# A change to a kernel

A Trainium2 kernel in raw Bass. Each change is traced through the code before it is run; then its result is given, and at the end why.

## The inputs

From the reference program:

~~~python
D_MODEL = 1024
BATCH = 1
SEQ = 256
DEPTH = 2
N_A_LAYERS = DEPTH // 2
N_B_LAYERS = DEPTH - N_A_LAYERS
S5_GROUP = 16
S5_GROUPS = D_MODEL // S5_GROUP
S5_STATE = 64
N_HEADS = 16
HEAD_DIM = D_MODEL // N_HEADS
MOBA_BLOCK = 256
MOBA_TOPK = 3
Q_CHUNK = 32
D_FF = 256 * ((8 * D_MODEL // 3 + 255) // 256)
EPS = 1e-6
NEG = -1e30
kernel_name = 'hybrid_s5_moba_macaron_yoco'
_drawn_inputs = setup_inputs
def setup_inputs(seed: int = 0) -> dict:
    key = jax.random.key(seed)
    ks = jax.random.split(key, 22)
    f32 = jnp.float32
    n_a, n_b = N_A_LAYERS, N_B_LAYERS
    G, P, GC = S5_GROUPS, S5_STATE, S5_GROUP
    def nrm(k, shape, scale):
        return jax.random.normal(k, shape, f32) * scale
    def gain(k, shape):
        return 1.0 + 0.02 * jax.random.normal(k, shape, f32)
    n_idx = jnp.arange(P, dtype=f32)
    return {
        'x': jax.random.normal(ks[0], (BATCH, SEQ, D_MODEL), f32),
        'ffn1_norm': gain(ks[1], (DEPTH, D_MODEL)),
        'ffn1_w_in': nrm(ks[2], (DEPTH, D_MODEL, 2 * D_FF), D_MODEL ** -0.5),
        'ffn1_w_out': nrm(ks[3], (DEPTH, D_FF, D_MODEL), D_FF ** -0.5),
        'mix_norm': gain(ks[4], (DEPTH, D_MODEL)),
        'ffn2_norm': gain(ks[5], (DEPTH, D_MODEL)),
        'ffn2_w_in': nrm(ks[6], (DEPTH, D_MODEL, 2 * D_FF), D_MODEL ** -0.5),
        'ffn2_w_out': nrm(ks[7], (DEPTH, D_FF, D_MODEL), D_FF ** -0.5),
        's5_a_re': -0.5 + 0.01 * jax.random.normal(ks[8], (n_a, G, P), f32),
        's5_a_im': math.pi * n_idx + 0.01 * jax.random.normal(ks[9], (n_a, G, P), f32),
        's5_b_re': nrm(ks[10], (n_a, G, P, GC), (2 * GC) ** -0.5),
        's5_b_im': nrm(ks[11], (n_a, G, P, GC), (2 * GC) ** -0.5),
        's5_c_re': nrm(ks[12], (n_a, G, GC, P), P ** -0.5),
        's5_c_im': nrm(ks[13], (n_a, G, GC, P), P ** -0.5),
        's5_d': nrm(ks[14], (n_a, D_MODEL), 1.0),
        's5_log_step': jax.random.uniform(ks[15], (n_a, G), f32, math.log(1e-3), math.log(1e-1)),
        's5_w_glu': nrm(ks[16], (n_a, D_MODEL, 2 * D_MODEL), D_MODEL ** -0.5),
        'kv_norm': gain(ks[17], (D_MODEL,)),
        'w_kv': nrm(ks[18], (D_MODEL, 2 * D_MODEL), D_MODEL ** -0.5),
        'w_q': nrm(ks[19], (n_b, D_MODEL, D_MODEL), D_MODEL ** -0.5),
        'w_o': nrm(ks[20], (n_b, D_MODEL, D_MODEL), D_MODEL ** -0.5),
        'final_norm': gain(ks[21], (D_MODEL,)),
    }
def setup_inputs(seed=0):
    import zlib
    import numpy as np
    out = dict(_drawn_inputs(seed))
    spreads = {}
    factors = {'ffn1_norm': 4.609,
     'mix_norm': 5.778,
     'ffn2_norm': 5.108,
     's5_a_re': 8.0,
     's5_b_re': 2.77,
     's5_b_im': 2.745,
     's5_c_re': 2.786,
     's5_c_im': 2.774,
     'kv_norm': 7.363,
     'final_norm': 2.751}
    for name, (base, spread) in spreads.items():
        noise = np.random.default_rng([zlib.crc32(name.encode()), seed]).standard_normal(out[name].shape)
        drawn = base * np.exp(spread * noise) if base else spread * noise
        out[name] = __import__('jax').numpy.asarray(drawn.astype(out[name].dtype))
    for name, factor in factors.items():
        out[name] = (out[name] * factor).astype(out[name].dtype)
    return out
~~~

## The kernel

This version passes the check below. Parts that the changes do not touch are left out, as marked.

~~~python
import math
from contextlib import ExitStack
import concourse.bass as bass
from concourse import mybir
ALU = mybir.AluOpType
ACT = mybir.ActivationFunctionType
F32 = mybir.dt.float32
F32R = mybir.dt.float32r
AX_X = mybir.AxisListType.X
P = 128
HP = P // 2
TOK = 256
TT = TOK // P
# ... lines 14 to 16 left out
FT = FF // P
HEADS = 16
HD = D // HEADS
PAIRS = HEADS // 2
SW = P + TOK
# ... lines 22 to 25 left out
STEP = 4
CH = TOK // STEP
NB = 512
HB = NB // 2
KU = 2
UW = KU * NB
RAW = 6
WS = 4
LEAD = 3
WARM = 13
SMALLS = 25
W2_SLOTS = 3
Z_SLOTS = 6
NEG = -1e30
ROUND = 1.5 * 2.0 ** 23
TWO_PI = (6.28125, 0.0019350051879882812, 2.0 * math.pi - 6.28125 - 0.0019350051879882812)
PI_LOW = 3.1415925
PHASES = [
    ("in", 11, DT, 0), ("out", 2, FT, None), ("glu", 4, DT, 0),
    ("in", 11, DT, 1), ("out", 2, FT, None),
    ("k", 2, DT, 0), ("v", 2, DT, 0), ("in", 11, DT, 1), ("out", 2, FT, None),
    ("q", 2, DT, 0), ("o", 2, DT, 1), ("in", 11, DT, 0), ("out", 2, FT, None),
]
# ... lines 49 to 54 stand in the diff
        self.n, self.name, self.blocks, self.kt, self.xbuf = n, name, blocks, kt, xbuf
        self.upb = kt // KU
        self.units = blocks * self.upb
def plan():
    out, unit, block, drained, acts, hid, sq, xt, xs, kq = [], 0, 0, 0, 0, 0, 0, 0, 0, 0
    for n, (name, blocks, kt, xbuf) in enumerate(PHASES):
        p = Phase(n, name, blocks, kt, xbuf)
        p.unit0, p.block0, p.hid0 = unit, block, hid
        p.drained0, p.kq0 = drained, kq
        p.acts0 = acts
        unit, block = unit + p.units, block + blocks
        if name in ("k", "q"):
            kq += TT * blocks
        else:
            drained += TT * blocks
        acts += TT * blocks if name in ("in", "glu") else 0
        hid += blocks if name == "in" else 0
        out.append(p)
    return out
def follow_ups(p, phases, b, j, chained=True):
    if p.n == 0 and b == 1:
        return [(p, 0, j - 2)] if j >= 2 else []
    if p.n == 0 and b == 2:
        return ([(p, 0, j + 2)] if j < 2 else []) + [(p, 1, j)]
# ... lines 79 to 84 stand in the diff
    blocks = [(p, b) for p in phases for b in range(p.blocks)]
    ctx = ExitStack()
    def sb(name, shape, dt=F32, where=None):
        return (where or ctx).enter_context(nc.sbuf_tensor(name, shape, dt))
    def sem(name):
        return ctx.enter_context(nc.semaphore(name))
    with ctx:
        raw = sb("raw", [P, RAW, UW])
        w_hi = sb("w_hi", [P, WS, UW], F32R)
        w_lo = sb("w_lo", [P, WS, UW], F32R)
        x0_hi = sb("x0_hi", [P, DT, TOK], F32R)
        x0_lo = sb("x0_lo", [P, DT, TOK], F32R)
        h = sb("h", [P, TT, D])
        prod = sb("prod", [P, 2, TT, HB])
        act_out = sb("act_out", [P, TT, HB])
        ident = sb("ident", [P, P])
        gains_skip = sb("gains_skip", [P, 8 * DT])
# ... lines 102 to 112 left out
        with ExitStack() as area:
            xt = sb("xt", [P, DT, TOK], F32, area)
        with ExitStack() as area:
# ... lines 116 to 121 left out
            u = sb("u", [P, DT, TOK], F32, area)
# ... lines 123 to 132 left out
        hid_hi = sb("hid_hi", [P, FT, TOK], F32R)
        hid_lo = sb("hid_lo", [P, FT, TOK], F32R)
# ... lines 135 to 140 left out
            c_early = sb("c_early", [P, 2, 2, PPT, STEP + 1, 32], F32, area)
            decay_even = sb("decay_even", [P, PPT, 2, CH], F32, area)
            skip_eye = sb("skip_eye", [P, DT, 32], F32, area)
            with ExitStack() as inner:
                tmp = sb("tmp", [P, 4, GP * S5_J], F32, inner)
            with ExitStack() as inner:
                c_late = sb("c_late", [P, 2, PPT, STEP + 1, 32], F32, inner)
                decay_odd = sb("decay_odd", [P, PPT, 2, CH], F32, inner)
        x1_hi = sb("x1_hi", [P, DT, TOK], F32R)
        x1_lo = sb("x1_lo", [P, DT, TOK], F32R)
        k_sb = sb("k_sb", [P, DT, TOK])
        v_sb = sb("v_sb", [P, TT, HEADS, HD + 1])
        q_sb = sb("q_sb", [P, DT, TOK])
        kq = sb("kq", [P, TT, NB])
        o_tok = sb("o_tok", [P, 2, TT, P])
        mn = sb("mn", [P, HEADS, TT])
        rsum = sb("rsum", [P, 2, 2 * TT])
# ... lines 158 to 163 stand in the diff
        LATE = (1, FINAL)
        SPLIT_IN_S5 = ((2, 0, 0), (2, 0, 1))
        def c_bd(d):
            return c_late if d % 3 == 2 else c_early[:, d % 3]
        def decay(d):
            return decay_odd if d % 2 else decay_even
        def w_blocks(d, cols):
# ... lines 171 to 176 stand in the diff
        def prep_bank(d):
            return 2 * d if d < 2 else TA
        def k_bank(d):
            return TB if d == 1 else TA
        def left(p, b):
            return WS if p.n in LATE and b == p.blocks - 1 else 0
        def bank(gb, tok):
            return 2 * ((gb + 1) % 2) + tok
        def halved(a):
            return a.rearrange("p (c x) -> p c x", c=2)
        landed = [sem(f"landed{i}") for i in range(RAW)]
        hi_done = sem("hi_done")
        lo_done = sem("lo_done")
        unit_used = sem("unit_used")
        tok0_done = sem("tok0_done")
        drained = sem("drained")
        kq_drained = sem("kq_drained")
        act_ready = sem("act_ready")
        hid_turned = sem("hid_turned")
        hid_hi_done = sem("hid_hi_done")
        hid_ready = sem("hid_ready")
# ... lines 198 to 281 left out
        def _(sp):
            def load(gu):
# ... lines 284 to 287 left out
                if gu == 0:
                    for i in range(KU):
                        cols = slice(NB * i, NB * i + NB)
# ... lines 291 to 310 left out
            for q in range(TT):
                for ready, cols in ((left_ready, slice(0, NB)), (right_ready, slice(NB, D))):
# ... lines 313 to 316 left out
        def _(pool):
            pool.memset(ident[:, :], 0.0).then_inc(pool_step, 1)
            pool.memset(mhalf[:, :], -0.5).then_inc(consts, 1)
            pool.wait_ge(pool_step, 1)
            pool.affine_select(out=ident[:, :], in_=ident[:, :], compare_op=ALU.not_equal, fill=1.0,
# ... lines 322 to 331 left out
            pool.tensor_tensor(eye[:, :], ident[:, 0:32], ident[:, 32:64], ALU.add)\
                .then_inc(pool_step, 1)
            for n in range(2, PPT):
                pool.wait_ge(pool_step, 3 + n)
                pool.tensor_tensor(eye[:, :], eye[:, :], ident[:, 32 * n:32 * n + 32], ALU.add)\
# ... lines 337 to 359 left out
            def cmul(o_r, o_i, a_r, a_i, b_r, b_i, t1, t2):
                tt(t1, a_r, b_r, ALU.mult)
                tt(t2, a_i, b_i, ALU.mult)
                tt(o_r, t1, t2, ALU.subtract)
# ... lines 364 to 406 left out
            made["half"], made["turn"] = steps[0], cur
# ... lines 408 to 421 left out
            tt(s(T1), s(T1), s(T2), ALU.subtract)
# ... lines 423 to 429 left out
            last = STEP - 1
            tt(t(2), w2[:, 0, 1], wide(FR), ALU.mult)
            tt(t(3), w2[:, 1, 1], wide(FI), ALU.mult)
            tt(w2[:, 0, last], t(2), t(3), ALU.subtract)
            tt(t(2), w2[:, 0, 1], wide(NFI), ALU.mult)
            tt(t(3), w2[:, 1, 1], wide(FR), ALU.mult)
            tt(w2[:, 1, last], t(2), t(3), ALU.subtract)
# ... lines 437 to 443 left out
            def mask_w(d):
                for g in range(2):
                    cols = slice(S5_J * g, S5_J * g + S5_J)
# ... lines 447 to 462 left out
            pool.wait_ge(unit_used, phases[1].unit0 + phases[1].units - WS)
# ... lines 464 to 476 left out
            pool.wait_ge(unit_used, phases[8].unit0 + phases[8].units)
            for q0, c0, w in ((0, 0, P), (P, P, TOK)):
# ... lines 479 to 481 left out
            for q0, c0, w in ((0, 0, P), (P, P, TOK)):
# ... lines 483 to 495 left out
        def _(act):
            act.dma_start(gains_skip[:, :], io["gains_skip"]).then_inc(par_in, 16)
            act.wait_ge(consts, 1)
            act.activation(act_out[:, 0, 0:TT], mhalf[:, :], ACT.Copy).then_inc(warm, 1)
            act.dma_start(sm[:, 0:3, :].rearrange("p n g -> p (n g)"), io["a_step"]).then_inc(s5_a_in, 16)
            tally = {"sq": 2 * TT}
            def split(gu):
# ... lines 503 to 507 left out
                act.activation(w_hi[:, gu % WS, :], raw[:, gu % RAW, :], ACT.Copy)\
                   .then_inc(hi_done, 1)
            def block_done(p, b, q):
                if q == 0:
                    act.wait_ge(tok0_done, p.block0 + b + 1)
                else:
                    act.wait_ge(unit_used, p.unit0 + (b + 1) * p.upb)
            def gate(p, b):
                for q in range(TT):
                    block_done(p, b, q)
                    if b == 0 and q == 0 and p.name == "in":
                        act.wait_ge(rs_ready, NORM[p.n])
                    if p.block0 + b > 0:
                        act.wait_ge(drained, p.drained0 + TT * (b - 1) + q + 1)
                    act.wait_ge(sq_done, tally["sq"])
                    if p.name == "in":
                        act.activation(act_out[:, q, :], ps[:, bank(p.block0 + b, q), 0:HB],
                                       ACT.Silu, scale=rs[:, q:q + 1]).then_inc(act_ready, 1)
                    else:
                        act.activation(act_out[:, q, :], ps[:, bank(p.block0 + b, q), HB:NB],
                                       ACT.Sigmoid).then_inc(act_ready, 1)
# ... lines 529 to 536 stand in the diff
                    act.wait_ge(sq_done, tally["sq"])
                    tally["sq"] += 1
                    act.activation(act_out[:, q, :] if w == HB else
                                   act_out[:, :, :].rearrange("p q x -> p (q x)"),
                                   h[:, q, w * b:w * b + w], ACT.Square,
                                   accum_out=ss[:, q, b:b + 1]).then_inc(sq_done, 1)
            def high_x(n, c):
                act.wait_ge(h_turned, turned[n, c] + 1)
                for gain, buf in X_OF[n]:
                    for i in range(2):
                        d = 2 * c + i
                        act.activation(x_hi[buf][:, d, :],
                                       ps[:, TA + turned[n, c] % 2, i * TOK:i * TOK + TOK],
                                       ACT.Copy, scale=gains[:, gain, d:d + 1]).then_inc(x_hi_done, 1)
            def drain_kq(p, b):
                if b == 0:
                    act.wait_ge(rs_ready, NORM[p.n])
                for q in range(TT):
                    block_done(p, b, q)
                    if p.kq0 or b:
                        act.wait_ge(kq_turned, p.kq0 + TT * b)
                    act.activation(kq[:, q, :], ps[:, bank(p.block0 + b, q), :], ACT.Copy,
                                   scale=rs[:, q:q + 1]).then_inc(kq_drained, 1)
# ... lines 560 to 567 stand in the diff
                if p.name in ("out", "o") and j == 0:
                    squares(p, b, NB)
                if p.n in (4, 8, 10) and j == 1:
                    for c in (2 * b, 2 * b + 1):
                        high_x(p.n, c)
                if p.name in ("k", "q") and j == 0:
                    drain_kq(p, b)
            def dense(n, chained=True):
                p = phases[n]
                for b in range(p.blocks):
# ... lines 578 to 583 stand in the diff
                            input_squares()
                        if n == 0 and b == 1 and j == 1:
                            s5_angles()
                        if n == 1 and b == 1 and 3 <= j < 3 + len(early_masks):
                            early_masks[j - 3]()
            def input_squares():
                act.wait_ge(warm, 1)
                for q in range(TT):
                    act.wait_ge(h_in[q], 16)
                    for c in range(2):
                        if q or c:
                            act.wait_ge(sq_done, 2 * q + c)
                        act.activation(act_out[:, :, :].rearrange("p q x -> p (q x)"),
                                       h[:, q, NB * c:NB * c + NB], ACT.Square,
                                       accum_out=ss[:, q, c:c + 1]).then_inc(sq_done, 1)
            def half_c(d, g):
                if d == 0 and g == 0:
# ... lines 601 to 603 left out
                cols = slice(S5_J * g, S5_J * g + S5_J)
                act.activation(c_bd(d)[:, :, :, :, cols].rearrange("p r g t j -> p r (g t) j"),
                               cp[:, :, PPT * d:PPT * d + PPT, :, :]
                               .rearrange("p r g t j -> p r (g t) j"),
                               ACT.Copy, scale=half[:, g:g + 1]).then_inc(c_ready, 1)
# ... lines 609 to 614 left out
            def split_first(i):
                cols = slice(NB * i, NB * i + NB)
                act.wait_ge(first_in[i], 16)
                act.activation(w_hi[:, 0, cols], raw[:, 0, cols], ACT.Copy)\
                   .then_inc(hi_done if i == KU - 1 else high_first, 1)
            act.wait_ge(par_in, 16)
            for d in range(DT):
                if d % 2 == 0:
                    act.wait_ge(x_in[d // 2], 16)
                act.activation(x_hi[0][:, d, :], xt[:, d, :], ACT.Copy, scale=gains[:, 0, d:d + 1])\
# ... lines 625 to 635 left out
            for i in range(LEAD):
                split(phases[2].unit0 + i)
            def input_tile(d):
                act.wait_ge(hn_turned, d // 2 + 1)
                act.activation(u[:, d, :].rearrange("p (s c) -> p s c", c=CH),
                               ps[:, HN_BANK[d // 2], d % 2 * TOK:d % 2 * TOK + TOK]
                               .rearrange("p (c s) -> p s c", s=STEP),
                               ACT.Copy, scale=gains[:, 1, d:d + 1]).then_inc(u_ready, 1)
            def prep_copy(d):
# ... lines 645 to 647 left out
                for g in range(2):
                    cols = slice(HP * g, HP * g + HP)
                    act.activation(w2_t[:, d % W2_SLOTS, :, :, cols].rearrange("p r s x -> p (r s) x"),
                                   ps[:, prep_bank(d) + g, :].rearrange("p (a x) -> p a x", x=HP),
                                   ACT.Copy).then_inc(prep_copied, 1)
            def k_copy(d):
                act.wait_ge(k_done, d + 1)
                act.activation(k_t[:, d, :, :].rearrange("p s x -> p (s x)"), ps[:, k_bank(d), 0:P],
                               ACT.Copy).then_inc(k_copied, 1)
            def mask_w(d):
                act.wait_ge(prep_done, d - 1)
                act.wait_ge(k_done, d - 1)
                for g in range(2):
                    cols = slice(S5_J * g, S5_J * g + S5_J)
                    act.activation(w_blocks(d, cols), w_columns(d), ACT.Copy, scale=half[:, g:g + 1])\
# ... lines 663 to 667 left out
            def gelu(d):
# ... lines 669 to 671 left out
                act.activation(z_place(d).rearrange("p (c s) -> p c s", s=STEP),
                               ps[:, 4 + d % 2, 0:TOK].rearrange("p (s c) -> p c s", c=CH),
                               ACT.Gelu_apprx_tanh).then_inc(z_ready, 1)
                act.wait_ge(z_ready, d + 1)
                act.activation(x_hi[0][:, d, :], z_place(d), ACT.Copy).then_inc(x_hi_done, 1)
# ... lines 677 to 694 left out
            for n, b, j in SPLIT_IN_S5:
                split(phases[n].unit0 + j + LEAD)
# ... lines 697 to 702 left out
            def exps(i):
                if i >= 2:
                    act.wait_ge(t_done, i - 1)
                for g in range(2):
                    for q, a, w in ((0, 0, P), (1, P, TOK)):
# ... lines 708 to 710 left out
            def pt_copy(i):
# ... lines 712 to 714 left out
                for g in range(2):
                    act.activation(pt[:, i % 2, g, :], ps[:, 2 + g, 0:SW], ACT.Copy)\
                       .then_inc(pt_ready, 1)
            def high_o(i):
                act.wait_ge(o_turned, i + 1)
                act.activation(x_hi[1][:, i, :], ps[:, 5, 0:TOK], ACT.Copy).then_inc(x_hi_done, 1)
            exps(0)
            drain_kq(phases[9], 1)
# ... lines 723 to 733 left out
            for q in range(TT):
                act.wait_ge(end_scaled, q + 1)
                act.wait_ge(end_rs, q + 1)
                act.activation(fin[:, q, 0:NB], fin[:, q, 0:NB], ACT.Copy, scale=rs[:, q:q + 1])\
                   .then_inc(left_ready, 1)
        @block.vector
        def _(dve):
# ... lines 741 to 745 left out
            def split(gu):
# ... lines 747 to 749 left out
                dve.tensor_tensor(w_lo[:, gu % WS, :], raw[:, gu % RAW, :],
                                  w_hi[:, gu % WS, :].bitcast(F32), ALU.subtract)\
# ... lines 752 to 757 left out
            def low_x(src, dst, d, gain=None):
                tally["x"] += 1
                dve.wait_ge(x_hi_done, tally["x"])
                if gain is None:
                    ins = dve.tensor_tensor(dst[1][:, d, :], src, dst[0][:, d, :].bitcast(F32),
                                            ALU.subtract)
                else:
                    ins = dve.scalar_tensor_tensor(dst[1][:, d, :], src, gains[:, gain, d:d + 1],
                                                   dst[0][:, d, :].bitcast(F32),
                                                   ALU.mult, ALU.subtract)
                ins.then_inc(x_ready, 1)
            def low_turned(n, c):
                dve.wait_ge(x_hi_done, tally["x"] + 2 * len(X_OF[n]))
                for gain, buf in X_OF[n]:
                    for i in range(2):
                        low_x(ps[:, TA + turned[n, c] % 2, i * TOK:i * TOK + TOK],
                              (x_hi[buf], x_lo[buf]), 2 * c + i, gain)
            def gated(p, b):
                for q in range(TT):
# ... lines 777 to 786 stand in the diff
                        cols = slice(HB * b, HB * b + HB)
                        link(dve.tensor_tensor(prod[:, 0, q, :], ps[:, bank(gb, q), 0:HB],
                                               act_out[:, q, :], ALU.mult))
                        dve.tensor_tensor(h[:, q, cols], h[:, q, cols], prod[:, 0, q, :], ALU.add)\
                           .then_inc(drained, 1)
# ... lines 792 to 801 stand in the diff
                    cols = slice(NB * b, NB * b + NB)
                    dve.scalar_tensor_tensor(h[:, q, cols], ps[:, bank(p.block0 + b, q), :],
                                             0.5 if p.name == "out" else 1.0, h[:, q, cols],
                                             ALU.mult, ALU.add).then_inc(drained, 1)
            def values(p, b):
                if b == 0:
                    dve.wait_ge(rs_ready, NORM[p.n])
                for q in range(TT):
                    block_done(p, b, q)
                    dve.tensor_scalar(v_sb[:, q, HEADS // 2 * b:HEADS // 2 * (b + 1), 0:HD],
                                      ps[:, bank(p.block0 + b, q), :]
                                      .rearrange("p (n x) -> p n x", x=HD),
                                      rs[:, q:q + 1], None, ALU.mult).then_inc(drained, 1)
            def turned_kq(p, b):
                for c in range(2):
                    t = p.kq0 + 2 * b + c
                    d = 4 * b + 2 * c
                    dve.wait_ge(kq_turned, t + 1)
                    dst = (k_sb if p.name == "k" else q_sb)[:, d:d + 2, :]
                    dve.tensor_scalar(dst.rearrange("p f x -> p (f x)"), ps[:, KT + c, :],
                                      1.0 if p.name == "k" else HD ** -0.5, None, ALU.mult)\
                       .then_inc(kq_ready, 1)
# ... lines 824 to 831 stand in the diff
                    residual(p, b)
                if p.n in (4, 8, 10) and j == 1:
                    for c in (2 * b, 2 * b + 1):
                        low_turned(p.n, c)
                if p.name == "v" and j == 0:
                    values(p, b)
                if p.name in ("k", "q") and j == 1:
                    turned_kq(p, b)
            def score_banks(i):
                return (0, 1) if i % 2 else (6, 7)
            def bias_min(i):
                dve.wait_ge(s_done, i + 1)
                dve.wait_ge(ds_ready, 2 * i + 2)
                if i >= 2:
                    dve.wait_ge(exp_done, 4 * (i - 1))
                for g in range(2):
                    n = 2 * i + g
                    for q, a, w in ((0, 0, P), (1, P, TOK)):
                        dve.tensor_tensor_reduce(out=sc[:, i % 2, g, a:a + w],
                                                 in0=ps[:, score_banks(i)[g], a:a + w],
                                                 in1=ds[:, n, a:a + w], scale=-1.0, scalar=3.0e38,
                                                 op0=ALU.add, op1=ALU.min,
                                                 accum_out=mn[:, n, q:q + 1]).then_inc(mn_ready, 1)
            def dense(n, chained=True):
                p = phases[n]
                for b in range(p.blocks):
# ... lines 858 to 863 stand in the diff
                            split(p.unit0 + b * p.upb + j + LEAD)
                        if n == 9 and b == 1 and j == 3:
                            bias_min(0)
            def split_first(i):
                cols = slice(NB * i, NB * i + NB)
                if i == KU - 1:
                    dve.wait_ge(hi_done, 1)
                else:
                    dve.wait_ge(high_first, 1)
                dve.tensor_tensor(w_lo[:, 0, cols], raw[:, 0, cols], w_hi[:, 0, cols].bitcast(F32),
                                  ALU.subtract).then_inc(lo_done if i == KU - 1 else low_first, 1)
            def half_table(a):
                w, n = CH // 2, GP // 2
                groups = slice(n * a, n * a + n)
                turn = [sm[:, i, groups].unsqueeze(2).broadcast_to([P, n, w]) for i in made["turn"]]
                part = [tmp[:, k, :].rearrange("p (g c) -> p g c", c=w) for k in range(2)]
                low, high = slice(0, w), slice(w, CH)
                def first(t, i, k):
# ... lines 882 to 885 left out
                    elif t is rotc:
                        dve.wait_ge(turns_done, 2 * a + 1)
                    link(dve.tensor_tensor(part[k], t[:, groups, low], turn[i], ALU.mult))
                def second(t, op):
                    dve.tensor_tensor(t[:, groups, high], part[0], part[1], op).then_inc(turns_done, 1)
                return [lambda: first(rotc, 0, 0), lambda: first(rots, 1, 1),
                        lambda: second(rotc, ALU.subtract),
                        lambda: first(rotc, 1, 0), lambda: first(rots, 0, 1),
# ... lines 894 to 906 left out
            p = phases[1]
            right = slice(NB, D)
            dve.wait_ge(sq_done, sq_at[1][0])
            link(dve.tensor_scalar(end_ms[:, 0, :], ss[:, :, 0], 1.0 / D, EPS, ALU.mult, ALU.add))
            for q in range(TT):
                block_done(p, 1, q)
                dve.scalar_tensor_tensor(h[:, q, right], ps[:, bank(p.block0 + 1, q), :], 0.5,
                                         h[:, q, right], ALU.mult, ALU.add).then_inc(drained, 1)
                dve.wait_ge(drained, p.drained0 + TT + q + 1)
                link(dve.tensor_tensor_reduce(out=prod[:, :, 0, :], in0=halved(h[:, q, right]),
# ... lines 917 to 923 left out
                for c in range(2):
                    dve.tensor_scalar(hn[:, q, NB * c:NB * c + NB], h[:, q, NB * c:NB * c + NB],
                                      rs[:, q:q + 1], None, ALU.mult).then_inc(hn_ready, 1)
                for i in range(LEAD):
                    if (q == 0) == (i == 0):
                        split(phases[2].unit0 + i)
# ... lines 930 to 934 left out
            def scan_tile(d):
# ... lines 936 to 944 left out
                dve.tensor_tensor(rot_in[:, :, 0, :], rot_a[:, :, 0, :], rot_b[:, :, 1, :],
                                  ALU.subtract)\
# ... lines 947 to 965 left out
                dve.tensor_tensor(states[:, b, :, 1, :], rot_a[:, :, 1, :], rot_b[:, :, 0, :],
                                  ALU.subtract).then_inc(st_ready, 1)
# ... lines 968 to 977 left out
            for n, b, j in SPLIT_IN_S5:
                split(phases[n].unit0 + j + LEAD)
# ... lines 980 to 995 left out
            turned_kq(phases[9], 1)
            for i in range(PAIRS + 2):
# ... lines 998 to 1001 left out
                if i >= 2:
                    low_x(ps[:, 5, 0:TOK], (x_hi[1], x_lo[1]), i - 2)
# ... lines 1004 to 1007 left out
            for q in range(TT):
                dve.tensor_tensor(fin[:, q, 0:NB], h[:, q, 0:NB], last_gain[:, 0:NB], ALU.mult)\
# ... lines 1010 to 1012 left out
            right = slice(NB, D)
            p = phases[FINAL]
            for q in range(TT):
                block_done(p, 1, q)
                link(dve.scalar_tensor_tensor(h[:, q, right], ps[:, bank(p.block0 + 1, q), :], 0.5,
                                              h[:, q, right], ALU.mult, ALU.add))
                link(dve.tensor_tensor_reduce(out=prod[:, :, 0, :], in0=halved(h[:, q, right]),
                                              in1=halved(h[:, q, right]), scale=1.0, scalar=0.0,
                                              op0=ALU.mult, op1=ALU.add,
                                              accum_out=ss[:, q, 1:2]))
                dve.scalar_tensor_tensor(end_ms[:, 1, q:q + 1], ss[:, q, 1:2], 1.0 / D,
                                         end_ms[:, 0, q:q + 1], ALU.mult, ALU.add)\
                   .then_inc(end_mean, 1)
                dve.wait_ge(end_rs, q + 1)
                dve.scalar_tensor_tensor(fin[:, q, right], h[:, q, right], rs[:, q:q + 1],
                                         last_gain[:, right], ALU.mult, ALU.mult)\
                   .then_inc(right_ready, 1)
        @block.tensor
# ... lines 1031 to 1048 stand in the diff
                    before = (p.n, c - 2) if c >= 2 else ({4: 2, 8: 4, 10: 8}[p.n], c + 2)
                    pe.wait_ge(x_ready, bank_read[before])
                for i in range(2):
                    for q in range(TT):
                        d = 2 * c + i
                        last = pe.transpose(ps[:, TA + t % 2, i * TOK + q * P:i * TOK + q * P + P],
                                            h[:, q, d * P:d * P + P], ident[:, :])
                last.then_inc(h_turned, 1)
            def turn_kq(p, b):
                pe.wait_ge(kq_drained, p.kq0 + TT * (b + 1))
                for c in range(2):
                    t = p.kq0 + 2 * b + c
                    if t >= 2:
                        pe.wait_ge(kq_ready, t - 1)
                    for i in range(2):
                        for q in range(TT):
                            a = (2 * c + i) * P
                            last = pe.transpose(ps[:, KT + c, i * TOK + q * P:i * TOK + q * P + P],
# ... lines 1067 to 1074 stand in the diff
                if p.n in (4, 8, 10) and j == 0:
                    pe.wait_ge(drained, p.drained0 + TT * (b + 1))
                    for c in (2 * b, 2 * b + 1):
                        turn_h(p, c)
                if p.name in ("k", "q") and j == 0:
                    turn_kq(p, b)
            def unit(p, b, j, toks=range(TT)):
                gu = p.unit0 + b * p.upb + j
                gb = p.block0 + b
                hi, lo = (hid_hi, hid_lo) if p.name == "out" else (x_hi[p.xbuf], x_lo[p.xbuf])
                if gu:
                    pe.wait_ge(lo_done, gu + 1)
                if p.name == "out" and b == 0:
                    pe.wait_ge(hid_ready, phases[p.n - 1].hid0 + j + 1)
                for q in toks:
                    if j == 0 and gb >= 2:
                        before, c = blocks[gb - 2]
                        if before.name in ("k", "q"):
                            pe.wait_ge(kq_drained, before.kq0 + TT * c + q + 1)
                        else:
                            pe.wait_ge(drained, before.drained0 + TT * c + q + 1)
                    o = ps[:, bank(gb, q), :]
                    for i in range(KU):
# ... lines 1098 to 1106 left out
                        a = slice(i * NB, i * NB + NB)
                        mm(o, x, w_hi[:, gu % WS, a], k == 0, False)
                        mm(o, x, w_lo[:, gu % WS, a], False, False)
                        last = mm(o, xl, w_hi[:, gu % WS, a], False, k == p.kt - 1)
                    if q == 0 and j == p.upb - 1:
                        last.then_inc(tok0_done, 1)
                if TT - 1 in toks:
                    last.then_inc(unit_used, 1)
            def dense(n, chained=True):
                p = phases[n]
                for b in range(p.blocks):
                    late = p.upb - left(p, b)
                    if (n, b) == (2, 0):
                        continue
                    for j in range(p.upb):
                        if j == late:
                            for q in range(TT):
                                for i in range(late, p.upb):
                                    unit(p, b, i, (q,))
                        if j >= late:
                            continue
# ... lines 1128 to 1133 stand in the diff
                pe.wait_ge(kq_ready, 4 + i // 2 + 1)
                if i == 1:
                    pe.wait_ge(kq_drained, phases[9].kq0 + TT)
                if i >= 2:
                    pe.wait_ge(mn_ready, 4 * (i - 1))
                for q, a, w in ((0, 0, P), (1, P, TOK)):
                    for g in range(2):
                        rows = slice(HD * g, HD * g + HD)
                        last = mm(ps[:, ((0, 1) if i % 2 else (6, 7))[g], a:a + w],
                                  q_sb[rows, i, q * P:q * P + P], k_sb[rows, i, 0:w], True, True)
                last.then_inc(s_done, 1)
            pe.wait_ge(consts, 2)
            for i in range(WARM):
                mm(ps[:, TB, 0:P], ident[:, :], ident[:, :], True, True)
            dense(0, False)
            dense(1)
            def prepare(d):
# ... lines 1151 to 1155 left out
                if d == 1:
                    pe.wait_ge(drained, phases[2].drained0)
                for r in range(2):
                    for t in range(STEP):
                        a = (STEP * r + t) * HP
                        for g in range(2):
                            rows = slice(HP * g, HP * g + HP)
                            last = pe.transpose(ps[:, prep_bank(d) + g, a:a + HP],
                                                w2_bd[rows, d % 2, r, t, :, :]
                                                .rearrange("p g j -> p (g j)"), ident[rows, rows])
                last.then_inc(prep_done, 1)
            def prepare_k(d):
# ... lines 1168 to 1174 left out
                for g in range(PPT):
                    rows = slice(32 * g, 32 * g + 32)
                    for r in range(2):
                        last = mm(ps[rows, k_bank(d), 0:P],
# ... lines 1179 to 1181 left out
                for g in range(PPT):
                    rows = slice(32 * g, 32 * g + 32)
                    last = mm(ps[rows, k_bank(d), 0:32], ident[rows, rows], skip_eye[rows, d, :],
                              False, True)
                last.then_inc(k_done, 1)
            def chunk_inputs(d):
# ... lines 1188 to 1191 left out
                for r in range(2):
                    for t in range(STEP):
                        for g in range(PPT):
                            rows = slice(32 * g, 32 * g + 32)
                            last = mm(ps[:, g, r * CH:r * CH + CH], w2_t[rows, d % W2_SLOTS, r, t, :],
                                      u[rows, d, t * CH:t * CH + CH], t == 0, t == STEP - 1)
                last.then_inc(v_done, 1)
            def direct_outputs(d):
# ... lines 1200 to 1205 left out
                for t in range(STEP):
                    for g in range(PPT):
                        rows = slice(32 * g, 32 * g + 32)
                        mm(ps[rows, 4 + b, t * CH:TOK], k_t[rows, d, t, :],
                           u[rows, d, 0:TOK - t * CH], t == 0, False)
            def state_outputs(d):
                b = d % 2
                pe.wait_ge(st_ready, 2 * (d + 1))
                for t in range(STEP):
                    for r in range(2):
                        for g in range(PPT):
                            rows = slice(32 * g, 32 * g + 32)
                            last = mm(ps[rows, 4 + b, t * CH + 1:t * CH + CH],
                                      c_bd(d)[:, r, g, t + 1, :],
                                      states[:, b, g, r, 0:CH - 1], False, r == 1)
                last.then_inc(y_done, 1)
            def turn_hn(q):
                for d in range(DT):
                    if d % 4 == 0:
                        pe.wait_ge(hn_ready, TT * q + d // 4 + 1)
                    a = d % 2 * TOK + q * P
                    last = pe.transpose(ps[:, HN_BANK[d // 2], a:a + P], hn[:, q, d * P:d * P + P],
                                        ident[:, :])
                    if q and d % 2:
                        last.then_inc(hn_turned, 1)
# ... lines 1231 to 1233 left out
            for i in range(2):
                mm(ps[:, HN_BANK[3], P:2 * P], ident[:, :], ident[:, :], True, True)
# ... lines 1236 to 1239 left out
            for d in range(DT):
# ... lines 1241 to 1245 left out
                if d == DT - 1:
                    pe.wait_ge(v_read, DT)
                    unit(phases[2], 0, 0)
                    unit(phases[2], 0, 1)
# ... lines 1250 to 1252 left out
            unit(phases[2], 0, 2)
            unit(phases[2], 0, 3)
# ... lines 1255 to 1257 left out
            def turn_probs(i):
                pe.wait_ge(exp_done, 4 * (i + 1))
                if i == 0:
                    pe.wait_ge(kq_drained, phases[9].kq0 + 2 * TT)
                else:
                    pe.wait_ge(pt_ready, 2 * i)
                for g in range(2):
                    for a in range(3):
                        last = pe.transpose(ps[:, 2 + g, a * P:a * P + P],
                                            pr[:, i % 2, g, a * P:a * P + P], ident[:, :])
                last.then_inc(t_done, 1)
            def head_output(i):
# ... lines 1270 to 1275 left out
                for g in range(2):
                    for q in range(TT):
                        a = (2 * q + g) * (HD + 1)
                        for c in range(q + 1):
                            last = mm(ps[:, 4, a:a + HD + 1], pt[:, i % 2, g, (q + c) * P:(q + c + 1) * P],
                                      v_sb[:, c, 2 * i + g, :], c == 0, c == q)
                last.then_inc(o_done, 1)
            def turn_output(i):
# ... lines 1284 to 1288 left out
                for q in range(TT):
                    last = pe.transpose(ps[:, 5, q * P:q * P + P], o_tok[:, i % 2, q, :], ident[:, :])
                last.then_inc(o_turned, 1)
            turn_kq(phases[9], 1)
# ... lines 1293 to 1304 left out
def kernel(**inputs):
# ... lines 1306 to 1310 left out
    def stream(w, halves):
        r, c = w.shape
        if halves:
            w = w.reshape(r // P, P, 2, c // NB, HB).transpose(3, 1, 0, 2, 4)
        else:
            w = w.reshape(r // P, P, c // NB, NB).transpose(2, 1, 0, 3)
# ... lines 1317 to 1322 left out
    arrays = {
        "x": _np.ascontiguousarray(x["x"][0].reshape(TT, P, D)),
        "xt": _np.ascontiguousarray(x["x"][0].T.reshape(DT, P, TOK).transpose(1, 0, 2)),
# ... lines 1326 to 1348 left out
    return _np.ascontiguousarray(got.reshape(1, TOK, D))
~~~

## The check

Each version is built for the chip and then run in the instruction-level simulator with its race detector on. The run must end, and the outputs must be finite and agree with the reference within bounds. A version can fail by a data race, a semaphore race, a deadlock, NaN or inf, wrong values, a read of memory that it has not written, or a refusal by the build. The simulator fills memory that was never written with NaN and refuses most reads of bytes that still belong to an earlier tile. The race detector takes semaphore waits and drains, with what follows from them, as order. Queue order serves between TensorE's matmuls and transposes, except in the row-tile case below; on another engine it does not order a compute instruction's write after an earlier compute instruction's read, whatever the distance. It also counts as data races, when nothing orders them, two engines on one PSUM bank and 32-partition quadrant, reads included; two matmuls from different row tiles of one tiling mode into one bank and quadrant; and two Pool instructions in which different Q7 cores both read or both write the same 16 partitions, the cores being counted from each operand's start partition. A wait on an engine's compute instruction covers its earlier compute instructions. Most reads of SBUF or PSUM bytes last written under another tensor's name are refused, padding included.

## Change 1, to the kernel above

~~~diff
--- before.py
+++ after.py
@@ -49,6 +49,8 @@
 WEIGHTS = ("in0", "out0", "glu", "in1", "out1", "k", "v", "in2", "out2", "q", "o", "in3", "out3")
 X_OF = {2: [(2, 1)], 4: [(3, 0), (4, 1)], 8: [(5, 0)], 10: [(6, 0)]}
 FINAL = 12
+BATCH = 4
+BATCHES = (0, 4, 8)
 TABLE_AT = (1, 3, 5, 7, 9, 11, 12, 13, 14, 15, 16, 17)
 class Phase:
     def __init__(self, n, name, blocks, kt, xbuf):
@@ -79,6 +81,21 @@
     if b:
         return [(p, b - 1, j)]
     return [(phases[p.n - 1], phases[p.n - 1].blocks - 1, j)] if chained else []
+def batch_behind(p, phases, b):
+    if p.name == "in" and b in BATCHES[1:]:
+        return p, range(b - BATCH, b)
+    if p.name == "out" and b == 0:
+        f = phases[p.n - 1]
+        return f, range(BATCHES[-1], f.blocks)
+    return p, range(0)
+def halves_behind(p, phases, b, j):
+    if p.name == "in" and b in BATCHES[1:] and j >= 2:
+        return p, b - BATCH + j - 2
+    if p.name == "in" and b - 1 in BATCHES[1:] and j in (1, 2):
+        return p, b - 1 - BATCH + 1 + j
+    if p.name == "out" and b == 0 and 2 <= j < 2 + phases[p.n - 1].blocks - BATCHES[-1]:
+        return phases[p.n - 1], BATCHES[-1] + j - 2
+    return None
 def trunk(nc, io, out):
     phases = plan()
     units = [(p, v) for p in phases for v in range(p.units)]
@@ -158,6 +175,8 @@
         last_gain = sb("last_gain", [P, D])
         x_hi, x_lo = (x0_hi, x1_hi), (x0_lo, x1_lo)
         fin = sb("fin", [P, TT, D])
+        sb("pad2", [P, 56])
+        prod2 = sb("prod2", [P, 2, TT, HB])
         ps = ctx.enter_context(nc.psum_tensor("ps", [P, 8, 512], F32))
         KT, TA, TB = 4, 6, 7
         HN_BANK = (4, 5, 6, 7)
@@ -171,6 +190,14 @@
             return w2_bd[:, d % 2, :, :, :, cols].rearrange("p r s g j -> p (r s) g j")
         def w_columns(d):
             return w2[:, :, :, PPT * d:PPT * d + PPT, :].rearrange("p r s g j -> p (r s) g j")
+        def prod_of(b):
+            i = b % BATCH
+            return prod[:, i] if i < 2 else prod2[:, i - 2]
+        def halves(a):
+            return a.rearrange("p (b h x) -> p b h x", h=2, x=HP)
+        def turned_block(b):
+            at, col = KT + b % BATCH // 2 * 2, b % 2 * HB
+            return ps[:, at:at + 2, col:col + HB].rearrange("p h (b x) -> p b h x", x=HP)
         def z_place(d):
             i = d % Z_SLOTS
             return prod[:, i // TT, i % TT, :] if i < 2 * TT else act_out[:, i - 2 * TT, :]
@@ -529,8 +556,8 @@
             def high_hidden(p, b):
                 hb = p.hid0 + b
                 act.wait_ge(hid_turned, hb + 1)
-                act.activation(hid_hi[:, 2 * b:2 * b + 2, :].rearrange("p f x -> p (f x)"),
-                               ps[:, KT + hb % 2, :], ACT.Copy).then_inc(hid_hi_done, 1)
+                act.activation(halves(hid_hi[:, 2 * b:2 * b + 2, :].rearrange("p f x -> p (f x)")),
+                               turned_block(b), ACT.Copy).then_inc(hid_hi_done, 1)
             def squares(p, b, w):
                 for q in range(TT):
                     act.wait_ge(drained, p.drained0 + TT * b + q + 1)
@@ -560,8 +587,6 @@
             def after(p, b, j):
                 if p.name in ("in", "glu") and j == 0:
                     gate(p, b)
-                if p.name == "in" and j == 2:
-                    high_hidden(p, b)
                 if p.name == "glu" and j == 1:
                     squares(p, b, HB)
                     high_x(p.n, b)
@@ -578,6 +603,9 @@
                     for j in range(p.upb):
                         for done in follow_ups(p, phases, b, j, chained):
                             after(*done)
+                        split_block = halves_behind(p, phases, b, j)
+                        if split_block:
+                            high_hidden(*split_block)
                         if j < p.upb - (LEAD if n == 1 and b else 0) and (n, b, j) not in SPLIT_IN_S5:
                             split(p.unit0 + b * p.upb + j + LEAD)
                         if n == 0 and b == 0 and j == 3:
@@ -777,10 +805,11 @@
                     dve.wait_ge(act_ready, p.acts0 + TT * b + q + 1)
                     gb = p.block0 + b
                     if p.name == "in":
-                        hb = p.hid0 + b
-                        if hb >= 2:
-                            dve.wait_ge(hid_turned, hb - 1)
-                        dve.scalar_tensor_tensor(prod[:, hb % 2, q, :], ps[:, bank(gb, q), HB:NB],
+                        if b >= BATCH:
+                            dve.wait_ge(hid_turned, p.hid0 + b - BATCH + 1)
+                        elif p.hid0:
+                            dve.wait_ge(hid_turned, p.hid0)
+                        dve.scalar_tensor_tensor(prod_of(b)[:, q, :], ps[:, bank(gb, q), HB:NB],
                                                  rs[:, q:q + 1], act_out[:, q, :],
                                                  ALU.mult, ALU.mult).then_inc(drained, 1)
                     else:
@@ -792,10 +821,10 @@
             def low_hidden(p, b):
                 hb = p.hid0 + b
                 dve.wait_ge(hid_hi_done, hb + 1)
-                dve.tensor_tensor(hid_lo[:, 2 * b:2 * b + 2, :].rearrange("p f x -> p (f x)"),
-                                  ps[:, KT + hb % 2, :],
-                                  hid_hi[:, 2 * b:2 * b + 2, :].rearrange("p f x -> p (f x)")
-                                  .bitcast(F32), ALU.subtract).then_inc(hid_ready, 1)
+                dve.tensor_tensor(halves(hid_lo[:, 2 * b:2 * b + 2, :].rearrange("p f x -> p (f x)")),
+                                  turned_block(b),
+                                  halves(hid_hi[:, 2 * b:2 * b + 2, :].rearrange("p f x -> p (f x)")
+                                         .bitcast(F32)), ALU.subtract).then_inc(hid_ready, 1)
             def residual(p, b):
                 for q in range(TT):
                     block_done(p, b, q)
@@ -824,8 +853,6 @@
             def after(p, b, j):
                 if p.name in ("in", "glu") and j == 0:
                     gated(p, b)
-                if p.name == "in" and j == 2:
-                    low_hidden(p, b)
                 if p.name == "glu" and j == 1:
                     low_turned(p.n, b)
                 if p.name in ("out", "o") and j == 0:
@@ -858,6 +885,9 @@
                     for j in range(p.upb):
                         for done in follow_ups(p, phases, b, j, chained):
                             after(*done)
+                        split_block = halves_behind(p, phases, b, j)
+                        if split_block:
+                            low_hidden(*split_block)
                         if n == 1 and p.upb * b + j in TABLE_AT:
                             last_turn[TABLE_AT.index(p.upb * b + j)]()
                         if j < p.upb - (LEAD if n == 1 and b else 0) and (n, b, j) not in SPLIT_IN_S5:
@@ -1031,18 +1061,25 @@
         def _(pe):
             def mm(o, w, x, start, stop):
                 return pe.matmul(o, w, x, start=start, stop=stop, skip_group_check=True)
-            def turn_hidden(p, b):
-                hb = p.hid0 + b
-                pe.wait_ge(drained, p.drained0 + TT * (b + 1))
-                if hb >= 2:
-                    pe.wait_ge(hid_ready, hb - 1)
-                if p.n == 7 and b < 2:
+            def turn(at, col, src):
+                for r in range(2):
+                    rows = slice(HP * r, HP * r + HP)
+                    last = pe.transpose(ps[:, at + r, col:col + HP], src[rows, :], ident[rows, rows])
+                return last
+            def turn_hidden(f, batch):
+                if not batch:
+                    return
+                pe.wait_ge(drained, f.drained0 + TT * (batch[-1] + 1))
+                if f.hid0 + batch[0]:
+                    pe.wait_ge(hid_ready, f.hid0 + batch[0])
+                if f.n == 7 and batch[0] == 0:
                     pe.wait_ge(kq_ready, 4)
-                for f in range(2):
-                    for q in range(TT):
-                        last = pe.transpose(ps[:, KT + hb % 2, f * TOK + q * P:f * TOK + q * P + P],
-                                            prod[:, hb % 2, q, f * P:f * P + P], ident[:, :])
-                last.then_inc(hid_turned, 1)
+                for b in batch:
+                    for i in range(2):
+                        for q in range(TT):
+                            last = turn(KT + b % BATCH // 2 * 2, b % 2 * HB + (2 * i + q) * HP,
+                                        prod_of(b)[:, q, i * P:i * P + P])
+                    last.then_inc(hid_turned, 1)
             def turn_h(p, c):
                 t = turned[p.n, c]
                 if c >= 2 or p.n != 2:
@@ -1067,8 +1104,6 @@
                                                 kq[:, q, a:a + P], ident[:, :])
                     last.then_inc(kq_turned, 1)
             def after(p, b, j):
-                if p.name == "in" and j == 1:
-                    turn_hidden(p, b)
                 if p.name == "glu" and j == 0:
                     pe.wait_ge(drained, p.drained0 + TT * (b + 1))
                     turn_h(p, b)
@@ -1128,6 +1163,8 @@
                         unit(p, b, j)
                         for done in follow_ups(p, phases, b, j, chained):
                             after(*done)
+                        if j == 1:
+                            turn_hidden(*batch_behind(p, phases, b))
                         if n == 9 and b == 1 and j >= 2:
                             scores(j - 2)
             def scores(i):
~~~

### Trace

**Step 1. Hunks in order.**
- Constants: `BATCH = 4`, `BATCHES = (0, 4, 8)`.
- Helpers `batch_behind` and `halves_behind` choose the blocks to turn (PE) and to split (ACT, DVE).
- SBUF: `pad2` (224 B per partition) and `prod2` (4096 B) after `fin`.
- `prod_of`, `halves`, `turned_block`: product slots, a view of `hid_hi` and `hid_lo` in SBUF, and a view over PSUM banks 4 to 7.
- ACT `high_hidden`: reads two banks; moved from `after` j == 2 to `halves_behind`.
- DVE `gated`: slot `prod_of(b)`, new `hid_turned` waits.
- DVE `low_hidden`: same view and same move.
- PE `turn`, `turn_hidden`: 64-row transposes, a batch at a time, `hid_turned` once per block; called at j == 1 from `dense`.

**Step 2. Schedule by hand.** An "in" phase has 11 blocks of upb = 8/2 = 4; "out" has 22/2 = 11 units. `batch_behind` at b=4 gives 0..3, at b=8 gives 4..7, at "out" b=0 gives 8..10. `halves_behind` gives (4,2)→0, (4,3)→1, (5,1)→2, (5,2)→3, (8,2)→4, (8,3)→5, (9,1)→6, (9,2)→7, and "out" j=2,3,4→8,9,10. Each block is turned and split once, in counter order, so `hid_hi_done` and `hid_ready` still count blocks.

**Step 3. Can it deadlock?** At (4,1) PE waits `drained` ≥ drained0+8, met by DVE's `gated` of block 3 at (4,0). `gated(4)` at (5,0) waits `hid_turned` ≥ hid0+1, given at (4,1). The batch at b=8 waits `hid_ready` ≥ hid0+4, given by the split at (5,2). In "out", unit j=8 waits `hid_ready` ≥ hid0+9; block 8 is turned after unit j=1 and split at j=2. `gated(10)` waits hid0+7, given at (8,1). No cycle is visible in the printed waits.

**Step 4. Are the values placed correctly?** `turn` takes `src[rows, :]`, [64,128], with a 64×64 identity into [128,64], the same form as `prepare`. Row half r lands in bank at+r, column b%2·256+(2i+q)·64. `turned_block` orders this as (i q), r, x, and `halves` splits f·256+q·128+r·64+x the same way. Shapes [128,4,2,64] agree. The write goes to fp32r in SBUF as before; each DVE instruction takes one PSUM tensor.

**Step 5. Do the row tiles share a bank?** Rows 0..63 write only bank 4 or 6, rows 64..127 only bank 5 or 7. The Trainium skill's PSUM page forbids different row tiles in one bank at once; `ps[:, at + r, ...]` keeps the two apart.

**Step 6. Product slots.** Blocks 0..3 use `prod[:,0]`, `prod[:,1]`, `prod2[:,0]`, `prod2[:,1]`. Block 4 reuses slot 0 after `hid_turned` ≥ hid0+1, and in later phases b < 4 waits for all earlier turns through `dve.wait_ge(hid_turned, p.hid0)`. In phase 3, slot 0 was last read by the DVE add of the glu phase; ACT's `drained` wait in `gate` stands before `act_ready`, so that order holds. `prod2` is written in phase 0, when S5 tensors of the scratch area may be alive; its place depends on the left-out allocations, and `pad2` may exist to clear them. That, and the space total, cannot be formed here.

**Step 7. Banks 6 and 7 are newly used for hidden halves; do their older users collide?** WARM writes bank 7 on PE; the first batch waits `drained`, which follows later units. In phase 4, `turn_h` writes 6 and 7 after block 1's unit 0; PE has by then passed `hid_ready` ≥ hid0+11 for unit (0,10), so both readers of block 10 are finished. For the first batch in phase 7, banks 4 and 5 have `pe.wait_ge(kq_ready, 4)`. For banks 6 and 7 the readers of `turn_h` end in `x_ready`; the unit's wait on that is probably in lines 1098 to 1106, left out. Nothing printed contradicts it.

**Step 8. Within a batch, can a reader start while PE still writes its bank?** Blocks 0 and 1 have b % 4 // 2 = 0, so both lie in banks 4 and 5: block 0 at columns 0..255, block 1 at 256..511. The PE loop runs
- block 0: eight transposes to banks 4 and 5, then `last.then_inc(hid_turned, 1)` (value hid0+1);
- block 1: eight more transposes to banks 4 and 5, then hid0+2.

The increment is inside `for b in batch`. ACT's `high_hidden(0)` has only `act.wait_ge(hid_turned, hb + 1)`, that is ≥ 1 in phase 0, and then reads `ps[:, 4:6, 0:256]` over all 128 partitions. Block 1's transposes, issued after that increment, write the same banks and quadrants. Disjoint columns do not help: the skill's PSUM page says a different address in the same bank and quadrant still collides.

**Step 9. Does an earlier wait on ACT cover block 1's turn?** PE order is unit(4,0), unit(4,1), batch 0..3, unit(4,2). To cover the batch ACT would need `unit_used` of (4,2), or `hid_turned` ≥ 2. Before `high_hidden(0)` at (4,2), ACT has done `gate(3)`, which waits on block 3, and splits through (4,1), which fill the slot of unit (4,0). The split's own wait is in left-out lines 503 to 507, but that slot calls for unit (4,0) only. The split of step (4,2) comes after `high_hidden`. If a split waited for (4,2), it would wait on a unit whose input slot it need not free. So nothing printed orders the read against block 1's writes.

**Step 10. Other pairs.** `low_hidden(0)` on DVE waits `hid_hi_done` ≥ 1, which carries only `hid_turned` ≥ 1, so it too is unordered with block 1's transposes. At (4,3) ACT's `high_hidden(1)` reads banks 4 and 5 and waits `hid_turned` ≥ 2, with no wait on `hid_ready`; `low_hidden(0)` may still be reading these banks on DVE. The removed code alternated `KT + hb % 2` and PE waited `hid_ready` before reusing a bank, which kept these apart. Blocks 2 and 3 repeat it in banks 6 and 7, blocks 8 and 9 in banks 4 and 5. The last block alone in its banks, 10, is free of it.

**Step 11. Weighing.** Indices, counts and transposes close; the hidden allocation leaves a small doubt about space or aliasing. The unordered bank sharing of blocks 0 and 1 exists on every schedule, first met in phase 0 around (4,2): PE writes against the ACT read, then ACT against DVE reads. The forecast is a data race reported as a PSUM bank conflict.

Verdict before the run: it fails with a data race (chance of passing: 6 in 100).

### Result

The version failed with a data race.

~~~text
PsumBankConflict: PSUM bank conflict (core 0): Activation READ(ps) and the earlier PE WRITE(ps) both use PSUM bank 4, partitions 0-31, and nothing orders them: the earlier instruction is PE instruction #244 and engine Activation is only synchronized with PE instructions through #237.
Prior Instruction I-4772 :  PE Matmult out=[dt.float32@ps_set+2496:[[4096, 128], [1, 64]]] in=[dt.float32@ident_set:[[128, 64], [1, 64]], dt.float32@prod_set+896:[[1024, 64], [1, 128]]] start_tensor_calc=True stop_tensor_calc=True is_transpose=True tile_size=(64, 128) tile_position=(0, 0) 
Current Instruction I-1253 : ACT Activation wait:S[hid_turned]>=1 out=[dt.float32r@hid_hi_set:[[5632, 128], [1, 512]]] in=[dt.float32@ps_set+2048:[[4096, 128], [64, 4], [512, 2], [1, 64]], 0, 1, 0] func=ActivationFunctionType.Copy  update:S[hid_hi_done]++1
~~~

## Trying a fix

Steps 8 to 10 found this. Block 0 increments `hid_turned` at PE #237. PE #244 is block 1's transpose at 2496, bank 4 column 448; Activation I-1253 reads from 2048 after `hid_turned` ≥ 1 only. Both banks' turns and the other reader's previous half must be awaited.

~~~diff
--- before.py
+++ after.py
@@ -556,5 +556,7 @@
             def high_hidden(p, b):
                 hb = p.hid0 + b
-                act.wait_ge(hid_turned, hb + 1)
+                act.wait_ge(hid_turned, p.hid0 + min(b // 2 * 2 + 2, p.blocks))
+                if b % 2:
+                    act.wait_ge(hid_ready, hb)
                 act.activation(halves(hid_hi[:, 2 * b:2 * b + 2, :].rearrange("p f x -> p (f x)")),
                                turned_block(b), ACT.Copy).then_inc(hid_hi_done, 1)
~~~

The first reader of a bank pair now waits for both blocks' transposes, with block 10 capped at 11, and DVE inherits that through `hid_hi_done`. The wait on `hid_ready` puts the odd block's ACT read after DVE's even one. Both counts are produced earlier in the schedule, so no cycle appears. The remaining risk is a second fault that this one hid, chiefly the placement of `prod2` over S5 scratch or an older user of banks 6 and 7. Chance of passing: 84 in 100.

The patched version passed the check.

The pass confirms that these waits order both uses of the pair's banks: PE's turns before the ACT read, and DVE's even half before ACT's odd one; neither was tested alone, and the patched version was not run on a chip. It cures the fault and keeps the batching. It gives up the overlap of `low_hidden(b - 1)` with `high_hidden(b)` for odd b. Another way to keep these two readers apart would be for `low_hidden` of an even block to wait until `hid_hi_done` counts both blocks of the pair.

## Why change 1 failed

Two engines may not use one PSUM bank and quadrant unordered, reads included. The Trainium skill's PSUM page measures PSUM_COLLISION and mostly wrong reads for overlapping accesses, at disjoint columns too, so on a chip the reads could return wrong data wherever these overlap. Before the change `KT + hb % 2` put consecutive blocks in different banks, and PE waited on `hid_ready` before reusing one.

The trace in hindsight. Step 8 decided it: the increment inside `for b in batch` and the shared banks are the message's pair. Step 9's search for a covering wait agrees with "only synchronized ... through #237", though it rested on left-out split waits.

Step 10 is false in part: "Blocks 2 and 3 repeat it in banks 6 and 7" does not hold for PE against ACT. Before `high_hidden(2)` at (5,1), `gate(4)` at (5,0) waits on block 4's last unit, which PE issues after the batch. Only the ACT and DVE pair repeats there; the `hid_ready` wait of the patched version orders it.

The space total of step 6 holds, since this version was built and run. The doubts of steps 6 and 7 about the place of `prod2` and the left-out waits on banks 6 and 7 brought no fault: the patched version keeps the same allocations and PE waits, and it passed.

To carry over. When a change batches PSUM producers and packs two results into one bank, check that every consumer is ordered against every write to the bank and quadrants that it reads, whichever columns the write fills, by coming after the write or before it, and that consumers on two different engines are ordered against each other there.
